# A change to a kernel

A Trainium2 kernel in Tile. Each change is traced through the code before it is run; then its result is given, and at the end why.

## The inputs

From the reference program:

~~~python
D_MODEL = 1024
BATCH = 1
SEQ = 1024
DEPTH = 1
MIX_WIDTH = D_MODEL
ATTN_WIDTH = MIX_WIDTH // 2
POOL_WIDTH = MIX_WIDTH - ATTN_WIDTH
HEAD_DIM = 64
N_HEADS = ATTN_WIDTH // HEAD_DIM
POOL_WINDOWS = (2, 4, 8, 16)
N_POOL_GROUPS = len(POOL_WINDOWS)
POOL_GROUP = POOL_WIDTH // N_POOL_GROUPS
D_FF = 4 * D_MODEL
PLE_DIM = 256
Q_BLOCK = 128
LN_EPS = 1e-5
RMS_EPS = 1e-6
DN_ALPHA = float((2 * DEPTH) ** 0.25)
DN_BETA = float((8 * DEPTH) ** -0.25)
PROJ_WIDTH = 3 * ATTN_WIDTH + POOL_WIDTH
kernel_name = "hymba_stickbreak_pool_deepnorm"
_first_inputs = setup_inputs
_narrow_inputs = setup_inputs
~~~

The reference program's inputs, by name, type and shape:

~~~text
x: float32 [1, 1024, 1024]
p: float32 [1, 1, 1024, 256]
emb_ln_g: float32 [1024]
emb_ln_b: float32 [1024]
w_in: float32 [1, 1024, 2048]
attn_out_g: float32 [1, 512]
w_pool: float32 [1, 4, 128, 128]
pool_scale: float32 [1, 512]
w_out: float32 [1, 1024, 1024]
ln1_g: float32 [1, 1024]
ln1_b: float32 [1, 1024]
w_up: float32 [1, 1024, 4096]
w_down: float32 [1, 4096, 1024]
ln2_g: float32 [1, 1024]
ln2_b: float32 [1, 1024]
w_ple: float32 [1, 256, 1024]
w_ple_gate: float32 [1, 1024, 1024]
ln3_g: float32 [1, 1024]
ln3_b: float32 [1, 1024]
~~~

## The kernel

This version passes the check below. Parts that the changes do not touch are left out, as marked.

~~~python
from contextlib import ExitStack
import concourse.bass as bass
import concourse.tile as tile
from concourse import mybir
from concourse.masks import make_identity
from concourse._compat import with_exitstack
F32 = mybir.dt.float32
F32R = mybir.dt.float32r
AF = mybir.ActivationFunctionType
ALU = mybir.AluOpType
AX = mybir.AxisListType
PSUM = bass.MemoryType.PSUM
DRAM = bass.MemoryType.DRAM
P = 128
S = 1024
D = 1024
NT = S // P
NK = D // P
CH = 512
NH = 8
HD = 64
FF = 4096
NF = FF // P
WINDOWS = (2, 4, 8, 16)
PAD = 16
ALPHA = float(2 ** 0.25)
LN_EPS = 1e-5
RMS_EPS = 1e-6
@with_exitstack
def hymba_layer(ctx: ExitStack, tc: tile.TileContext, x, p, emb_g, emb_b, w_in, attn_g, w_pool,
                pool_scale, w_out, ln1_g, ln1_b, w_up, w_down, ln2_g, ln2_b, w_ple, w_gate,
                ln3_g, ln3_b, out):
    nc = tc.nc
    V, A, G, T = nc.vector, nc.scalar, nc.gpsimd, nc.tensor
    x, out, p = x[0], out[0], p[0, 0]
    w_in, w_pool, w_out, w_up, w_down = w_in[0], w_pool[0], w_out[0], w_up[0], w_down[0]
    w_ple, w_gate = w_ple[0], w_gate[0]
    const = ctx.enter_context(tc.tile_pool(name="const", bufs=1))
    small = ctx.enter_context(tc.tile_pool(name="small", bufs=4))
    sb = ctx.enter_context(tc.tile_pool(name="sb", bufs=1))
    pspool = ctx.enter_context(tc.tile_pool(name="ps", bufs=1, space=PSUM))
    dram = ctx.enter_context(tc.tile_pool(name="dram", bufs=1, space=DRAM))
    BUFS = {"X": 8, "K": 14, "ra": 6, "at": 4, "VS": 3, "DG": 1, "wr": 2, "wt": 4}
    def slot(tag, name, dt=F32):
        return sb.tile([P, 1024], dt, name=name, tag=tag, bufs=BUFS[tag])
    def big(name):
        return sb.tile([P, 2048], F32R, name=name, tag="X", bufs=BUFS["X"])
    def bank(tag, name="bk"):
        return pspool.tile([P, CH], F32, name=name, tag=tag, bufs=2)
    def split(src, h, l, eng=None):
        A.copy(out=h, in_=src)
        (eng or V).tensor_tensor(out=l, in0=src, in1=h.bitcast(F32), op=ALU.subtract)
    def mm3(ps, lh, ll, rh, rl, start, stop, **kw):
        T.matmul(ps, lhsT=lh, rhs=rh, start=start, stop=False, **kw)
        T.matmul(ps, lhsT=lh, rhs=rl, start=False, stop=False, **kw)
        T.matmul(ps, lhsT=ll, rhs=rh, start=False, stop=stop, **kw)
    def load(dst, src):
        nc.sync.dma_start(out=dst, in_=src)
    def load_split(src, h, l, shape=None, eng=None):
        raw = slot("wr", "wraw")
        load(raw.rearrange(*shape[:1], **shape[1]) if shape else raw, src)
        split(raw, h, l, eng)
    def load_rows(tag, vec, name):
        t = slot(tag, name)
        load(t, vec.unsqueeze(0).broadcast_to([P, D]))
        return t
    def col_block(w, c0):
        h, l = slot("wt", "wh", F32R), slot("wt", "wl", F32R)
        sh = ("p (k c) -> p k c", dict(c=P))
        load_split(w[:, c0:c0 + P].rearrange("(k p) c -> p k c", p=P), h, l, sh)
        return h.rearrange(sh[0], **sh[1]), l.rearrange(sh[0], **sh[1])
    def norm_stats(src, tag="", st=None):
        if st is None:
            st = small.tile([P, 2, 6], F32, name="st", tag="st" + tag)
            for n in range(2):
                V.bn_stats(out=st[:, n, :], in_=src[:, n * CH:(n + 1) * CH])
        mv = small.tile([P, 2], F32, name="mv", tag="mv" + tag)
        V.bn_aggr(out=mv, in_=st)
        var = small.tile([P, 1], F32, name="var", tag="var" + tag)
        V.tensor_scalar_add(out=var, in0=mv[:, 1:2], scalar1=LN_EPS)
        rs = small.tile([P, 1], F32, name="rs", tag="rs" + tag)
        G.tensor_tensor(out=rs, in0=var, in1=mhalf[:, 0:1], op=ALU.pow)
        return mv, rs
    def norm_apply(src, dst, g, b, stats, done=None):
        mv, rs = stats
        parts = [slice(0, CH), slice(CH, D)] if done else [slice(0, D)]
        for cs in parts:
            V.scalar_tensor_tensor(out=dst[:, cs], in0=src[:, cs], scalar=mv[:, 0:1],
                                   in1=g[:, cs], op0=ALU.subtract, op1=ALU.mult)
        for cs in parts:
            V.scalar_tensor_tensor(out=dst[:, cs], in0=dst[:, cs], scalar=rs, in1=b[:, cs],
                                   op0=ALU.mult, op1=ALU.add)
            if done:
                done(cs)
    def layer_norm(src, dst, g, b, tag="", st=None, done=None):
        norm_apply(src, dst, g, b, norm_stats(src, tag, st), done)
    def transposed(src, tags, k0, n):
        tp = bank(tags, "tp")
        for j in range(n):
            T.transpose(tp[:, j * P:(j + 1) * P], src[:, (k0 + j) * P:(k0 + j + 1) * P], ident)
        return tp[:, 0:n * P].rearrange("p (k t) -> p k t", t=P)
    ident = const.tile([P, P], F32, name="ident")
    make_identity(nc, ident)
    mhalf = const.tile([P, 16], F32, name="mhalf")
    V.memset(mhalf, -0.5)
    rc = const.tile([P, 16], F32, name="rc")
    for i in range(16):
        V.memset(rc[:, i:i + 1], 1.0 / (i + 1))
    hm = const.tile([P, 2], F32, name="hm")
# ... lines 110 to 112 left out
    eps = const.tile([P, 1], F32, name="eps")
    V.memset(eps, RMS_EPS)
    osc = const.tile([P, NK], F32, name="osc")
    xspill = dram.tile([NT, P, D], F32, name="xspill")
    xh = [[big("xh").rearrange("p (k t) -> p k t", t=CH) for _ in range(2)] for _ in range(2)]
    xl = [[big("xl").rearrange("p (k t) -> p k t", t=CH) for _ in range(2)] for _ in range(2)]
    def x_ap(parts, k, c):
        return parts[c][k // 4][:, k % 4, :]
    wv, xt, xn = [], {}, {}
    for kk in range(4):
        wv.append((slot("at" if kk < 2 else "ra", "wvh", F32R),
                   slot("at" if kk < 2 else "ra", "wvl", F32R)))
    vspill = dram.tile([NT, P, D], F32, name="vspill")
    mspill = dram.tile([NK, P, S], F32, name="mspill")
    def fetch0(i):
        xt[i] = slot("K", "xt")
        load(xt[i], x[i * P:(i + 1) * P, :])
    def fetch_wv(kk):
        load_split(w_in[kk * 256:(kk + 1) * 256, 1024:1536]
                   .rearrange("(k p) c -> p k c", p=P), *wv[kk],
                   ("p (k c) -> p k c", dict(c=CH)), G if kk else V)
    def norm0(i):
        xn[i] = slot("K", "xn")
        layer_norm(xt[i], xn[i], g0, b0)
        ts = slice(i % 4 * P, (i % 4 + 1) * P)
        for q in range(2):
            tp = transposed(xn[i], "b4", 4 * q, 4)
            split(tp, xh[i // 4][q][:, :, ts], xl[i // 4][q][:, :, ts])
    def values(i):
        ts = slice(i % 4 * P, (i % 4 + 1) * P)
        pv = bank("b0", "pv")
        for k in range(NK):
            wh, wl = wv[k // 2]
            cs = slice(k % 2 * CH, (k % 2 + 1) * CH)
            mm3(pv, x_ap(xh, k, i // 4)[:, ts], x_ap(xl, k, i // 4)[:, ts], wh[:, cs], wl[:, cs],
                k == 0, k == NK - 1)
        vst = slot("ra", "vst", F32R)
        parts = vst.rearrange("p (h w d) -> p h w d", w=2, d=HD)
        split(pv.rearrange("p (h d) -> p h d", d=HD), parts[:, :, 0, :], parts[:, :, 1, :])
        load(vspill[i], vst.bitcast(F32))
    class Stream:
        def __init__(self):
            self.parts, self.names, self.due, self.rate = [], [], 0.0, 0.0
        def add(self, steps, name=None):
            self.parts.append(steps)
            self.names.append(name)
        def run(self, n):
            while n > 0 and self.parts:
                if next(self.parts[0], None) is None:
                    self.parts.pop(0)
                    self.names.pop(0)
                else:
                    n -= 1
        def share(self, amount):
            self.due += amount * self.rate
            self.run(int(self.due))
            self.due -= int(self.due)
        def until(self, name):
            while name in self.names:
                self.run(1)
        def finish(self):
            self.run(1 << 30)
# ... lines 175 to 181 left out
    def fetch(c0):
        if c0 not in loaded:
            loaded[c0] = col_block(w_in, c0)
    def proj_chunk(c0, c, evacuate):
        fetch(c0)
        wh, wl = loaded[c0]
        pq = bank("b0", "pq")
        for k in range(NK):
            mm3(pq, wh[:, k, :], wl[:, k, :], x_ap(xh, k, c), x_ap(xl, k, c),
                k == 0, k == NK - 1)
            if k == 1 and blocks.index(c0) + 1 < len(blocks):
                fetch(blocks[blocks.index(c0) + 1])
            if k == NK - 1:
                evacuate(slice(c * CH, (c + 1) * CH), pq)
            yield True
    def queries_keys(pr):
        t = {}
        def q_out(cs, pq):
            if "qs" not in t:
                t["qs"] = [slot("K", "qs", F32R) for _ in range(2)]
            for j in range(2):
                r, r2, qs = rows[j], rows[1 - j], t["qs"][j]
                A.copy(out=qs[r, cs], in_=pq[r])
                V.tensor_tensor(out=qs[r2, cs], in0=pq[r], in1=qs.bitcast(F32)[r, cs],
                                op=ALU.subtract)
        def k_out(cs, pq):
            if "kl" not in t:
                t["kl"] = [slot("K", "kl", F32R) for _ in range(2)]
                t["kh"] = [slot("K", "kh", F32R) for _ in range(2)]
                for j in range(2):
                    G.memset(t["kl"][j].bitcast(F32)[rows[1 - j], :], 0.0)
            for j in range(2):
                r, kh = rows[j], t["kh"][j]
                hf = kh.bitcast(F32)
                A.copy(out=kh[r, cs], in_=pq[r])
                V.tensor_tensor(out=t["kl"][j][r, cs], in0=pq[r], in1=hf[r, cs], op=ALU.subtract)
                nc.sync.dma_start(out=hf[rows[1 - j], cs], in_=hf[r, cs])
# ... lines 219 to 222 left out
    def head_parts(t, j):
        return t["qs"][j], t["kh"][j], t["kl"][j]
    pspill = dram.tile([NT, P, D], F32, name="pspill")
    def embed_start(half):
        praw = slot("VS", "praw").rearrange("p (i e) -> p i e", e=256)
        load(praw, p[half * CH:(half + 1) * CH, :].rearrange("(i q) e -> q i e", q=P))
        if half == 0:
            for k in range(2):
                pw.append((slot("K", "pwh", F32R), slot("K", "pwl", F32R)))
                load_split(w_ple[k * P:(k + 1) * P, :], *pw[k])
        ph, pl = [slot("K", nm, F32R).rearrange("p (k t) -> p k t", t=CH) for nm in ("ph", "pl")]
        for i in range(4):
            ts = slice(i * P, (i + 1) * P)
            split(transposed(praw[:, i, :], "b6", 0, 2), ph[:, :, ts], pl[:, :, ts])
        pt.append((ph, pl))
    def embed(i):
        ts = slice(i % 4 * P, (i % 4 + 1) * P)
        ph, pl = pt[i // 4]
        pe = slot("wt" if i < 4 else "VS", "pe")
        for c in range(2):
            cs = slice(c * CH, (c + 1) * CH)
            ps = bank("b2", "pe")
            for k in range(2):
                mm3(ps, ph[:, k, ts], pl[:, k, ts], pw[k][0][:, cs], pw[k][1][:, cs],
                    k == 0, k == 1)
            A.copy(out=pe[:, cs], in_=ps)
        embedded[i] = pe
    def leave_embed(i):
        load(pspill[i], embedded[i])
# ... lines 252 to 254 left out
    def leave0(i):
        load(xspill[i], xn[i])
    with tc.manual_schedule(engines={mybir.EngineType.SP}):
# ... lines 258 to 295 left out
    V.tensor_copy(out=diag[:, S - P:S], in_=ident)
    oraw = {}
    RATES = (0.37, 0.6)
    AHEAD = 3
    def head_values(pr, j):
        vs, h = slot("VS", "vs", F32R), 2 * pr + j
        load(vs.bitcast(F32).rearrange("p (t d) -> p t d", d=P),
             vspill[:, :, h * P:(h + 1) * P].rearrange("t p d -> p t d"))
        return vs.rearrange("p (t d) -> p t d", d=P)
    class Tile:
        def __init__(self, pr, j, t):
            self.pr, self.j, self.t, self.n = pr, j, t, (t + 1) * P
# ... lines 308 to 326 left out
        V.tensor_tensor_scan(out=rr[:, 0:n][:, ::-1], data0=rr[:, 0:n][:, ::-1],
                             data1=diag[:, S - n:S][:, ::-1], initial=0.0,
                             op0=ALU.mult, op1=ALU.add)
        G.tensor_tensor(out=aa[:, 0:n - 1], in0=aa[:, 0:n - 1], in1=rr[:, 1:n], op=ALU.mult)
# ... lines 331 to 346 left out
    def gather(k):
# ... lines 348 to 354 left out
        ob = small.tile([HD, 2 * P], F32, name="ob", bufs=2)
        A.copy(out=ob, in_=o[HD:P, 0:2 * P])
        if k.pr not in oraw:
            oraw[k.pr] = slot("K", "oraw")
        V.tensor_tensor(out=oraw[k.pr][rows[k.j], (k.t - 1) * P:(k.t + 1) * P],
                        in0=o[0:HD, 0:2 * P], in1=ob, op=ALU.add)
    def rms_square(pr):
        sq[pr] = slot("ra", "sq")
        A.activation(out=sq[pr], in_=oraw[pr], func=AF.Square)
    def rms_stats(pr):
        pm = bank("b6", "pm")[:, 0:2 * NT]
        for i in range(NT):
            T.matmul(pm[:, 2 * i:2 * i + 2], lhsT=sq[pr][:, i * P:(i + 1) * P], rhs=hm,
                     start=True, stop=True)
        rs = small.tile([P, 2 * NT], F32, name="rms", bufs=2)
        A.activation(out=rs, in_=pm, func=AF.Identity, bias=eps)
        G.tensor_tensor(out=rs, in0=rs, in1=mhalf, op=ALU.pow)
        ms[pr] = slot("K", "ms")
        G.tensor_copy(out=ms[pr].rearrange("p (n d) -> p n d", d=HD),
                      in_=rs.unsqueeze(2).broadcast_to([P, 2 * NT, HD]))
    def rms_apply(pr, c):
        cs = slice(c * CH, (c + 1) * CH)
        pb = bank("b6", "pb")
        for i in range(4):
            T.transpose(pb[:, i * P:(i + 1) * P],
                        ms[pr][:, (4 * c + i) * P:(4 * c + i + 1) * P], ident)
        V.scalar_tensor_tensor(out=oraw[pr][:, cs], in0=oraw[pr][:, cs],
                               scalar=osc[:, pr:pr + 1], in1=pb, op0=ALU.mult, op1=ALU.mult)
        if pr < 3 and c:
            load(mspill[pr], oraw[pr])
    pooled = {}
    def pool_steps(g):
        t = {}
        def u_out(cs, pq):
            if not t:
                t["h"], t["l"] = slot("K", "uh", F32R), slot("K", "ul", F32R)
            split(pq, t["h"][:, cs], t["l"][:, cs])
        return [proj_chunk(1536 + g * P, c, u_out) for c in range(2)] + [pool_group(g, t)]
    def pool_group(g, t):
        uh, ul = t["h"], t["l"]
        w = WINDOWS[g]
        wpr = small.tile([P, P], F32, name="wpr", bufs=1)
        load(wpr, w_pool[g])
        wph = small.tile([P, P], F32R, name="wph", bufs=1)
        wpl = small.tile([P, P], F32R, name="wpl", bufs=1)
        split(wpr, wph, wpl)
        y = slot("K", "y")
        for c in range(2):
            cs = slice(c * CH, (c + 1) * CH)
            pp = bank("b0", "pp")
            mm3(pp, wph, wpl, uh[:, cs], ul[:, cs], True, True)
            A.activation(out=y[:, cs], in_=pp, func=AF.Identity, scale=osc[:, 4 + g:5 + g])
            yield True
        s, n = y, 1
        while n < w:
            s2 = slot("K", "s2")
            G.tensor_tensor(out=s2[:, n:], in0=s[:, n:], in1=s[:, 0:S - n], op=ALU.add)
            A.copy(out=s2[:, 0:n], in_=s[:, 0:n])
            s, n = s2, 2 * n
        d = pooled[g] = slot("K", "pooled")
        V.scalar_tensor_tensor(out=d, in0=s, scalar=1.0 / w, in1=y, op0=ALU.mult,
                               op1=ALU.subtract)
        e = small.tile([P, 16], F32, name="e", bufs=2)
        V.tensor_tensor(out=e[:, 0:w - 1], in0=s[:, 0:w - 1], in1=rc[:, 0:w - 1], op=ALU.mult)
        V.tensor_tensor(out=d[:, 0:w - 1], in0=e[:, 0:w - 1], in1=y[:, 0:w - 1],
                        op=ALU.subtract)
        if g:
            load(mspill[4 + g], d)
    sq, ms = {}, {}
    tiles = [Tile(pr, j, t) for pr in range(4) for j in range(2) for t in range(NT)]
    groups = [pool_steps(g) for g in (3, 2, 1, 0)]
    for g in range(4):
        fill.add(groups[g][0])
        if g:
            fill.add(groups[g - 1][2])
        fill.add(groups[g][1])
    fill.add(groups[3][2])
    later = {}
    with tc.manual_schedule(engines={mybir.EngineType.PE}):
        for n in range(-AHEAD, len(tiles)):
            if n >= 0:
                k = tiles[n]
                turn(k)
            if n + AHEAD < len(tiles):
                ahead = tiles[min(n + AHEAD + 1, len(tiles) - 1)]
                if ahead.j == 0 and ahead.t % 4 == 0:
                    fill.until((ahead.pr, ahead.t // 4))
                weigh(tiles[n + AHEAD])
            fill.rate = RATES[0] if n < 48 else RATES[1]
            if n < 0:
                fill.run(3)
            else:
# ... lines 447 to 449 left out
                for f, *args in later.pop(n, ()):
                    f(*args)
                if k.j == 1 and k.t == NT - 1:
                    rms_square(k.pr)
                    later.setdefault(n + 2, []).append((rms_stats, k.pr))
# ... lines 455 to 460 left out
        rms_apply(3, 1)
    mixh, mixl = {}, {}
    NG = NF // 2
    korder = (7, 6, 5, 4, 0, 1, 2, 3)
    def mix(k):
        both = big("mix")
        mixh[k], mixl[k] = both[:, 0:S], both[:, S:2 * S]
        raw = pooled[0] if k == 4 else oraw[3] if k == 3 else None
        if raw is None:
            raw = slot("K", "mraw")
            load(raw, mspill[k])
        split(raw, mixh[k], mixl[k])
    OPS = {"p1": ("a11", "b11"), "p2": ("a12", "b21"), "p3": ("s4", "b22"), "p4": ("a22", "t4"),
           "p5": ("s1", "t1"), "p6": ("s2", "t2"), "p7": ("s3", "t3")}
    L, R = slice(0, CH), slice(CH, S)
    def tt(eng, o, i0, i1, op=ALU.subtract):
        eng.tensor_tensor(out=o, in0=i0, in1=i1, op=op)
    xb = {}
    def x_pair(name):
        xb[name] = [[slot("K", name + w, F32R).rearrange("p (k t) -> p k t", t=CH)
                     for _ in range(2)] for w in "hl"]
    def x_op(name, k):
        h, l = xb[name]
        if name[0] == "t":
            return h[:, k, :], l[:, k, :]
        return h[k // 2][:, k % 2, :], l[k // 2][:, k % 2, :]
    def x_split(name, tp, ts):
        h, l = xb[name]
        for m in range(2):
            split(tp[:, 2 * m:2 * m + 2, :], h[m][:, :, ts], l[m][:, :, ts])
    xval = {}
    tokens = "p (k t) -> p k t"
    def normed(i, tps):
        t = i % 4
        ts = slice(t * P, (t + 1) * P)
        xval[i] = slot("ra" if i < 6 else "K", "xval")
        if i < 4:
            for cs, name, tp in zip((L, R), ("b11", "b21"), tps):
                A.copy(out=xval[i][:, cs].rearrange(tokens, t=P), in_=tp)
                x_split(name, tp, ts)
            return
        x_sum("t1", t, tps)
        x_sum("t2", t, tps)
        if i > 5:
            x_parts("t2", t)
        x_split("b22", tps[1], ts)
    def x_sum(name, t, tps=None, eng=V):
        b11, b21, t1, t2 = [xval[i][:, cs] for i in (t, t + 4) for cs in (L, R)]
        v = lambda u: u.rearrange(tokens, t=P)
        if name == "t1":
            tt(V, v(t1), tps[0], v(b11))
        elif name == "t2":
            tt(V, v(t2), tps[1], v(t1))
        elif name == "t3":
            tt(eng, b11, t2, b11)
        else:
            tt(eng, b21, b21, t2)
    def x_parts(name, t, eng=V):
        if name not in xb:
            xb[name] = [big(name + w).rearrange(tokens, t=CH) for w in "hl"]
        b11, b21, t1, t2 = [xval[i][:, cs] for i in (t, t + 4) for cs in (L, R)]
        ts = slice(t * P, (t + 1) * P)
        split({"t1": t1, "t2": t2, "t3": b11, "t4": b21}[name].rearrange(tokens, t=P),
              xb[name][0][:, :, ts], xb[name][1][:, :, ts], eng)
    wraw, wop = {}, {}
    def up_load(g, f):
        wraw[g, f] = slot("wr" if f == 0 else "DG", "uraw")
        load(wraw[g, f].rearrange("p (k c) -> p k c", c=P),
             w_up[:, (2 * g + f) * P:(2 * g + f + 1) * P].rearrange("(k p) c -> p k c", p=P))
    def up_high(g, names, val, tag):
        h, l = slot(tag, "uh", F32R), slot(tag, "ul", F32R)
        A.copy(out=h, in_=val)
        for name, cs in zip(names, (L, R)):
            wop[g, name] = h[:, cs], l[:, cs]
        return lambda: tt(V, l, val, h.bitcast(F32))
    lows = {}
    def up_first_high(g, tag="at"):
        lows[g, 0] = up_high(g, ("a11", "a12"), wraw[g, 0], tag)
    def up_s21(g):
        r1, r2 = wraw[g, 0], wraw[g, 1]
        s21 = wraw[g, 2] = slot("VS", "s21")
        tt(V, s21[:, R], r2[:, L], r2[:, R], ALU.add)
        tt(V, s21[:, L], s21[:, R], r1[:, L])
    def up_s21_high(g):
        lows[g, 1] = up_high(g, ("s2", "s1"), wraw[g, 2], "wt")
    def up_s3(g):
        tt(V, wraw[g, 1][:, L], wraw[g, 0][:, L], wraw[g, 1][:, L])
    def up_s3_high(g):
        lows[g, 2] = up_high(g, ("s3", "a22"), wraw[g, 1], "wt")
    def up_s4(g):
        tt(V, wraw[g, 0][:, R], wraw[g, 0][:, R], wraw[g, 2][:, L])
    def up_s4_high(g):
        both = slot("VS", "s4", F32R)
        wop[g, "s4"] = both[:, L], both[:, R]
        val = wraw[g, 0][:, R]
        A.copy(out=both[:, L], in_=val)
        lows[g, 3] = lambda: tt(V, both[:, R], val, both.bitcast(F32)[:, L])
    hspill = dram.tile([NG, P, 7 * CH], F32, name="hspill")
    tspill = dram.tile([NG, P, 4 * CH], F32, name="tspill")
    rspill = dram.tile([NT, P, D], F32, name="rspill")
    dsum = {}
    def down_fetch(g):
        dsum[g] = [slot("K", "draw") for _ in range(2)]
        for f in range(2):
            load(dsum[g][f], w_down[(2 * g + f) * P:(2 * g + f + 1) * P, :])
    def down_sums(g):
        r = dsum[g]
        tt(G, r[0][:, L], r[0][:, R], r[0][:, L])
        tt(G, r[0][:, R], r[1][:, R], r[0][:, R])
        tt(G, r[1][:, R], r[1][:, R], r[0][:, L])
        tt(G, r[1][:, L], r[1][:, L], r[1][:, R])
    def down_out(g):
        for n, (f, cs) in enumerate(((1, R), (0, L), (0, R), (1, L))):
            load(tspill[g, :, n * CH:(n + 1) * CH], dsum[g][f][:, cs])
    hid, ups = {}, {}
    def hidden(g, n):
        if (g, n) not in hid:
            hid[g, n] = slot("ra", "hid%d" % n)
        return hid[g, n]
    def square(o):
        A.activation(out=o, in_=o, func=AF.Square)
    def relu2(o, src=None):
        A.activation(out=o, in_=o if src is None else src, func=AF.Relu)
        square(o)
    def quarter(g, name):
        n, cs = {"a11": (0, L), "a12": (0, R), "s2": (1, L), "s1": (1, R), "s4": (2, L),
                 "s3": (2, R), "a22": (3, L), "a21": (3, R)}[name]
        return hidden(g, n)[:, cs]
    def up(g, name):
        a, b = OPS[name]
        wh, wl = wop[g, a]
        ab = "b4" if g % 2 == 0 else "b0"
        key = {"p5": "B", "p3": "B", "p2": "C"}.get(name, "A")
        first = name in ("p1", "p5", "p2")
        if first:
            ups[g, key] = bank("b2" if key == "B" else ab, "pu")
        for k in range(4):
            xh1, xl1 = x_op(b, k)
            ks = slice(k * P, (k + 1) * P)
            mm3(ups[g, key], wh[:, ks], wl[:, ks], xh1, xl1, first and k == 0, True,
                skip_group_check=not first or k > 0)
    def keep(g, name):
        A.copy(out=quarter(g, name), in_=ups[g, "A"])
    def take(g, name, key):
        o = quarter(g, name)
        tt(V, o, ups[g, key], o, ALU.add)
    def hidden_sums(g, n):
        q = lambda name: quarter(g, name)
        if n == 0:
            tt(V, q("s1"), q("a21"), q("a22"), ALU.add)
            tt(V, q("s2"), q("s1"), q("a11"))
        else:
            tt(V, q("s4"), q("a12"), q("s2"))
            tt(V, q("s3"), q("a11"), q("a21"))
    def hidden_out(g, n):
        load(hspill[g, :, n * S:min(n * S + S, 7 * CH)],
             hidden(g, n)[:, L] if n == 3 else hidden(g, n))
    g1 = load_rows("VS", ln1_g[0], "g1")
    b1 = load_rows("VS", ln1_b[0], "b1")
    x_pair("b11")
    x_pair("b21")
    xr = {}
    accs = ("b0", "b2", "b4")
    engines = {"V": V, "G": G}
    takes = ("VVVVVVVV", "GVGVGVGV", "GGGGGGVG")
    for i in range(3):
        xr[i] = slot("at", "xr")
        load(xr[i], xspill[i])
    for r0 in range(0, NT, 3):
        tiles = range(r0, min(NT, r0 + 3))
        acc = {(i, c): bank(accs[i - r0], "acc") for i in tiles for c in range(2)}
        if r0 == 3:
            x_pair("b22")
        for n, k in enumerate(korder):
            wh, wl = slot("wt", "wh", F32R), slot("wt", "wl", F32R)
            load_split(w_out[k * P:(k + 1) * P, :], wh, wl, eng=engines[takes[r0 // 3][n]])
            if r0 == 0:
                mix(k)
            for i in tiles:
                ts = slice(i * P, (i + 1) * P)
                for c in range(2):
                    cs = slice(c * CH, (c + 1) * CH)
                    mm3(acc[i, c], mixh[k][:, ts], mixl[k][:, ts], wh[:, cs], wl[:, cs],
                        n == 0, n == NK - 1)
        if r0 + 3 >= NT:
            for name in ("t2", "t1", "t3", "t4"):
                for t in range(2):
                    if name > "t2":
                        x_sum(name, t)
                    if name < "t4":
                        x_parts(name, t)
            up_load(0, 0)
            up_load(1, 0)
            up_load(0, 1)
            up_first_high(0)
            lows[0, 0]()
            up_first_high(1, "wt")
            up_s21(0)
            break
        for i in tiles:
            for c in range(2):
                cs = slice(c * CH, (c + 1) * CH)
                V.scalar_tensor_tensor(out=xr[i][:, cs], in0=xr[i][:, cs], scalar=ALPHA,
                                       in1=acc[i, c], op0=ALU.mult, op1=ALU.add)
            layer_norm(xr[i], xr[i], g1, b1)
            tps = [transposed(xr[i], "b6", 4 * q, 4) for q in range(2)]
            normed(i, tps)
            load(rspill[i], xr[i])
            if i + 3 < NT:
                xr[i + 3] = slot("at", "xr")
                load(xr[i + 3], xspill[i + 3])
    ET = mybir.EngineType
    with tc.manual_schedule(engines={ET.PE, ET.DVE, ET.Activation, ET.Pool}):
        stats = {}
        for i in (6, 7):
            for c in range(2):
                cs = slice(c * CH, (c + 1) * CH)
                V.scalar_tensor_tensor(out=xr[i][:, cs], in0=xr[i][:, cs], scalar=ALPHA,
                                       in1=acc[i, c], op0=ALU.mult, op1=ALU.add)
            stats[i] = norm_stats(xr[i])
        lows[1, 0]()
        up(0, "p1")
        up(0, "p2")
        norm_apply(xr[6], xr[6], g1, b1, stats[6])
        for t in range(2):
            x_parts("t4", t)
        keep(0, "a11")
        take(0, "a11", "C")
        up(1, "p1")
        keep(1, "a11")
        up_s21_high(0)
        relu2(quarter(0, "a11"))
        norm_apply(xr[7], xr[7], g1, b1, stats[7])
        up(1, "p2")
        tps = [transposed(xr[6], "b6", 4 * q, 4) for q in range(2)]
        normed(6, tps)
        lows[0, 1]()
        tps = [transposed(xr[7], "b2", 4 * q, 4) for q in range(2)]
        normed(7, tps)
        for i in (6, 7):
            load(rspill[i], xr[i])
        for t in (2, 3):
            x_sum("t4", t, eng=G)
            x_parts("t1", t)
        take(1, "a11", "C")
        up_s3(0)
        up_s3_high(0)
        for t in (2, 3):
            x_sum("t3", t)
            x_parts("t3", t)
        lows[0, 2]()
        relu2(quarter(1, "a11"))
        for t in (2, 3):
            x_parts("t4", t, G)
        up_s4(0)
        up_s4_high(0)
        lows[0, 3]()
        down_fetch(0)
    NS = NG // 2
    stages = (("p1", "p2"), ("p6", "p5"), ("p3", "p7"), ("p4",))
    raws = (("at", "at"), ("K", "wr"), ("wt", "wt"), ("ra", "at"))
    draw, dop, dlow = {}, {}, {}
    def down_load(s, j, q):
        g = 2 * s + q
        for side in range(2):
            raw = draw[g, j, side] = slot(raws[j][q], "draw%d" % j)
            w1, w2 = [w_down[(2 * g + f) * P:(2 * g + f + 1) * P, :] for f in range(2)]
            if side == 0:
                load(raw[:, 0:CH if j == 3 else S], hspill[g, :, j * S:min(j * S + S, 7 * CH)])
            elif j == 1:
                load(raw, tspill[g, :, 0:2 * CH])
            else:
                t3, t4 = tspill[g, :, 2 * CH:3 * CH], tspill[g, :, 3 * CH:4 * CH]
                for cs, src in zip((L, R), ((w1[:, L], w2[:, L]), None, (w2[:, R], t3),
                                            (t4,))[j]):
                    load(raw[:, cs], src)
    def down_high(s, j, q):
        g = 2 * s + q
        for side in range(2):
            raw = draw[g, j, side]
            if j == 3:
                both = slot("K", "dop", F32R)
                h, l, raw = both[:, L], both[:, R], raw[:, L]
            elif j == 2:
                h, l = slot("K", "doph", F32R), slot("K", "dopl", F32R)
            else:
                both = big("dop")
                h, l = both[:, 0:S], both[:, S:2 * S]
            A.copy(out=h, in_=raw)
            if side:
                tt(G, l, raw, h.bitcast(F32))
            else:
                dlow[g, j] = l, raw, h.bitcast(F32)
            for name, cs in zip(stages[j], (L, R)):
                dop[g, OPS[name][side]] = h[:, cs], l[:, cs]
    def down_low(s, j, q):
        tt(V, *dlow[2 * s + q, j])
    xtags = ["DG", "VS", "VS", "VS", "ra", "ra", "ra", "ra"]
    xres = {}
    def fetch_rows(i):
        xres[i] = slot(xtags[i], f"xres{i}")
        load(xres[i], rspill[i])
    ALL = {ET.PE, ET.DVE, ET.Activation, ET.Pool, ET.SP}
    started = set()
    def into(r, t, c, src):
        i, cs = 4 * r + t, slice(c * CH, (c + 1) * CH)
        if (i, c) in started:
            V.tensor_tensor(out=xres[i][:, cs], in0=xres[i][:, cs], in1=src, op=ALU.add)
        else:
            started.add((i, c))
            V.scalar_tensor_tensor(out=xres[i][:, cs], in0=xres[i][:, cs], scalar=ALPHA,
                                   in1=src, op0=ALU.mult, op1=ALU.add)
    takers = {"p1": (0, 0), "p6": (0, 1), "p7": (1, 1), "p4": (1, 0), "p5": (1, 1), "p3": (0, 1),
              "p2": (0, 0)}
    sums = {}
    def down(s, name, t):
        a, b = OPS[name]
        ts = slice(t * P, (t + 1) * P)
        first = name in ("p1", "p5", "p2")
        key = "A" if name in ("p1", "p6", "p7", "p4") else "C" if name == "p2" else "B"
        if first:
            sums[t, key] = bank("b0" if key == "C" or key == "B" and t > 1 else
                                "b6" if key == "B" else "b2" if t < 2 else "b4", "pd")
        ps = sums[t, key]
        for q in range(2):
            (ah, al), (bh, bl) = dop[2 * s + q, a], dop[2 * s + q, b]
            mm3(ps, ah[:, ts], al[:, ts], bh, bl, first and q == 0, True,
                skip_group_check=not first or q > 0)
        r, c = takers[name]
        into(r, t, c, ps)
    SEQ = [("p1", t) for t in range(4)]
    SEQ += [(name, t) for t in range(4) for name in ("p2", "p6")]
    SEQ += [(name, t) for name in ("p5", "p3", "p7", "p4") for t in range(4)]
    PLAN = {0: [("h", 0, 2, 0)], 1: [("d", 1, 1, 0)], 2: [("l", 0, 2, 0), ("d", 1, 0, 0)],
            3: [("h", 0, 2, 1), ("d", 1, 1, 1)], 5: [("l", 0, 2, 1)], 7: [("h", 0, 3, 0)],
# ... lines 796 to 801 left out
    FIRST = {6: [("h", 0, 2, 0)], 8: [("l", 0, 2, 0), ("h", 0, 2, 1)], 10: [("l", 0, 2, 1)],
             12: [("h", 0, 3, 0), ("d", 1, 0, 0)], 13: [("l", 0, 3, 0)],
             14: [("h", 0, 3, 1), ("d", 1, 1, 0)], 15: [("l", 0, 3, 1), ("d", 1, 0, 1)],
             16: [("h", 1, 0, 0)], 17: [("d", 1, 1, 1)], 18: [("l", 1, 0, 0)],
             20: [("h", 1, 0, 1), ("d", 1, 2, 0)], 21: [("l", 1, 0, 1)],
             22: [("h", 1, 1, 0)], 23: [("d", 1, 2, 1)], 24: [("l", 1, 1, 0)],
             25: [("h", 1, 1, 1), ("d", 1, 3, 0)], 26: [("d", 1, 3, 1)], 27: [("l", 1, 1, 1)]}
    def beside(s, n):
        plan = (PLAN if s else FIRST).get(n, ())
        for what, nx, j, q in plan:
            if s + nx < NS:
                acts[what](s + nx, j, q)
    with tc.manual_schedule(engines=ALL):
        for g in range(NG):
            n1, n2 = g + 1 if g + 1 < NG else None, g + 2 if g + 2 < NG else None
            m = g if g < 4 else g + 1
            up(g, "p6")
            keep(g, "a21")
            if g:
                relu2(quarter(g - 1, "a21"))
                up_s4_high(g)
                lows[g, 2]()
                if n1:
                    lows[n1, 0]()
            if n1:
                up_load(n1, 1)
                down_sums(m)
            else:
                for i in range(3):
                    fetch_rows(i)
                down_load(0, 1, 0)
            up(g, "p5")
            if g:
                lows[g, 3]()
                hidden_sums(g - 1, 0)
                hidden_out(g - 1, 1)
            if n2:
                up_load(n2, 0)
            if not n1:
                down_high(0, 0, 0)
                down_load(0, 1, 1)
            up(g, "p7")
            keep(g, "a22")
            take(g, "a22", "B")
            if g:
                hidden_sums(g - 1, 1)
# ... lines 848 to 850 left out
            if m + 1 < NG:
                down_fetch(m + 1)
            if not n1:
                down_low(0, 0, 0)
                relu2(quarter(g, "a22"))
                down_high(0, 0, 1)
            if n1:
                if g:
                    up(n1, "p1")
                    keep(n1, "a11")
                relu2(quarter(g, "a22"))
                up_s21(n1)
                if g:
                    up(n1, "p2")
                    take(n1, "a11", "C")
                up_s21_high(n1)
                if not n2:
                    for q in range(2):
                        down_load(0, 0, q)
            up(g, "p4")
            relu2(quarter(g, "a12"), ups[g, "A"])
            hidden_out(g, 0)
            hidden_out(g, 3)
            if g == 3:
                down_sums(4)
            if n1:
                if g:
                    relu2(quarter(n1, "a11"))
                lows[n1, 1]()
                up_s3(n1)
            else:
                down_low(0, 0, 1)
                down_high(0, 1, 0)
            up(g, "p3")
            take(g, "a21", "B")
            if n1:
                up_s4(n1)
                up_s3_high(n1)
                if n2:
                    up_first_high(n2)
            else:
                down_low(0, 1, 0)
# ... lines 893 to 895 left out
            if g == 3:
                down_out(4)
                down_fetch(5)
        for s in range(NS - 1):
            for n, (name, t) in enumerate(SEQ):
                down(s, name, t)
                if s == 0:
                    g = NG - 1
                    if n == 0:
                        relu2(quarter(g, "a21"))
                        down_low(0, 1, 1)
                        down_load(0, 2, 1)
# ... lines 908 to 910 left out
                    if n == 2:
                        for i in range(4, NT):
                            fetch_rows(i)
                    if n == 3:
# ... lines 915 to 917 left out
    gw, graw = [], []
    tags = iter(["at"] * 4 + ["wt"] * 4)
    g2 = load_rows("K", ln2_g[0], "g2")
    b2 = load_rows("K", ln2_b[0], "b2")
    def gate_rest(k):
        h, l = gw[k]
        G.tensor_tensor(out=l, in0=graw[k], in1=h.bitcast(F32), op=ALU.subtract)
    def gate_weights(k):
        if k < 4:
            gw.append((slot(next(tags), "gwh", F32R), slot(next(tags), "gwl", F32R)))
        else:
            both = big("gw")
            gw.append((both[:, 0:D], both[:, D:2 * D]))
        graw.append(slot("ra" if k % 4 < 2 else "wr", "graw"))
        load(graw[k], w_gate[k * P:(k + 1) * P, :])
        A.copy(out=gw[k][0], in_=graw[k])
    for k in range(4):
        gate_weights(k)
        gate_rest(k)
    x2 = {}
    def norm2(i):
        layer_norm(xres[i], xres[i], g2, b2, "2")
    def turn2(i):
        both = big("x2")
        x2[i] = [both[:, w * S:(w + 1) * S].rearrange("p (k t) -> p k t", t=P) for w in range(2)]
        tps = [transposed(xres[i], "b0", 4 * q, 4) for q in range(2)]
        for q, tp in enumerate(tps):
            A.copy(out=x2[i][0][:, 4 * q:4 * q + 4, :], in_=tp)
        return tps
    def rest2(i, tps):
        for q, tp in enumerate(tps):
            ks = slice(4 * q, 4 * q + 4)
            V.tensor_tensor(out=x2[i][1][:, ks, :], in0=tp, in1=x2[i][0].bitcast(F32)[:, ks, :],
                            op=ALU.subtract)
    def gate(i, sg, pe, cs, c, eng):
        (xh2, xl2) = x2[i]
        pg = bank("b6" if c % 2 else "b4", "pg")[:, 0:cs.stop - cs.start]
        for k in range(NK):
            mm3(pg, xh2[:, k, :], xl2[:, k, :], gw[k][0][:, cs], gw[k][1][:, cs],
                k == 0, k == NK - 1)
        A.activation(out=sg[:, cs], in_=pg, func=AF.Sigmoid)
        eng.tensor_tensor(out=sg[:, cs], in0=sg[:, cs], in1=pe[:, cs], op=ALU.mult)
    def merge(i, sg, cs):
        V.scalar_tensor_tensor(out=xres[i][:, cs], in0=xres[i][:, cs], scalar=ALPHA,
                               in1=sg[:, cs], op0=ALU.mult, op1=ALU.add)
    def store(i, cs):
        load(out[i * P:(i + 1) * P, cs], xres[i][:, cs])
    halves = (slice(0, CH), slice(CH, D))
    quarters = [slice(c, c + 256) for c in range(0, D, 256)]
    with tc.manual_schedule(engines={mybir.EngineType.PE, mybir.EngineType.DVE}):
# ... lines 968 to 974 left out
        with tc.manual_schedule(engines={mybir.EngineType.Pool}):
# ... lines 976 to 1008 left out
        st = small.tile([P, 4, 6], F32, name="st", tag="st4")
        for c, cs in enumerate(quarters):
# ... lines 1011 to 1014 left out
_INS = ['x', 'p', 'emb_ln_g', 'emb_ln_b', 'w_in', 'attn_out_g', 'w_pool', 'pool_scale', 'w_out',
        'ln1_g', 'ln1_b', 'w_up', 'w_down', 'ln2_g', 'ln2_b', 'w_ple', 'w_ple_gate',
        'ln3_g', 'ln3_b']
_OUTS = [((1, 1024, 1024), 'float32')]
def kernel(**inputs):
# ... lines 1020 to 1026 left out
    for name in _INS:
        a = _np.ascontiguousarray(inputs[name])
        arrays[f"in_{name}_dram"] = a
        args.append(nc.dram_tensor(f"in_{name}_dram", a.shape, _mybir.dt.from_np(a.dtype), kind="ExternalInput").ap())
    for i, (shape, dtype) in enumerate(_OUTS):
        dt = _mybir.dt.from_np(_np.dtype(dtype))
        args.append(nc.dram_tensor(f"out_{i}_dram", shape, dt, kind="ExternalOutput").ap())
# ... lines 1034 to 1039 left out
~~~

## The check

Each version is built for the chip and then run in the instruction-level simulator with its race detector on. The run must end, and the outputs must be finite and agree with the reference within bounds. A version can fail by a data race, a semaphore race, a deadlock, NaN or inf, wrong values, a read of memory that it has not written, or a refusal by the build. The simulator fills memory that was never written with NaN and refuses most reads of bytes that still belong to an earlier tile. Tile gives a tile its slot at its first write; tiles of one tag take their slots in the order in which the code first writes them, while other ready work may be reordered; a deadlock over slots is found when the kernel is built.

## Change 1, to the kernel above

~~~diff
--- before.py
+++ after.py
@@ -56,8 +56,8 @@
         T.matmul(ps, lhsT=ll, rhs=rh, start=False, stop=stop, **kw)
     def load(dst, src):
         nc.sync.dma_start(out=dst, in_=src)
-    def load_split(src, h, l, shape=None, eng=None):
-        raw = slot("wr", "wraw")
+    def load_split(src, h, l, shape=None, eng=None, raw=None):
+        raw = slot("wr", "wraw") if raw is None else raw
         load(raw.rearrange(*shape[:1], **shape[1]) if shape else raw, src)
         split(raw, h, l, eng)
     def load_rows(tag, vec, name):
@@ -501,9 +501,8 @@
             return
         x_sum("t1", t, tps)
         x_sum("t2", t, tps)
-        if i > 5:
-            x_parts("t2", t)
-        x_split("b22", tps[1], ts)
+        if i < 6:
+            x_split("b22", tps[1], ts)
     def x_sum(name, t, tps=None, eng=V):
         b11, b21, t1, t2 = [xval[i][:, cs] for i in (t, t + 4) for cs in (L, R)]
         v = lambda u: u.rearrange(tokens, t=P)
@@ -515,16 +514,24 @@
             tt(eng, b11, t2, b11)
         else:
             tt(eng, b21, b21, t2)
-    def x_parts(name, t, eng=V):
+    def x_part(name, t):
         if name not in xb:
             xb[name] = [big(name + w).rearrange(tokens, t=CH) for w in "hl"]
         b11, b21, t1, t2 = [xval[i][:, cs] for i in (t, t + 4) for cs in (L, R)]
         ts = slice(t * P, (t + 1) * P)
-        split({"t1": t1, "t2": t2, "t3": b11, "t4": b21}[name].rearrange(tokens, t=P),
-              xb[name][0][:, :, ts], xb[name][1][:, :, ts], eng)
+        val = {"t1": t1, "t2": t2, "t3": b11, "t4": b21}[name].rearrange(tokens, t=P)
+        return val, xb[name][0][:, :, ts], xb[name][1][:, :, ts]
+    def x_high(name, *ts):
+        for t in ts:
+            val, h, l = x_part(name, t)
+            A.copy(out=h, in_=val)
+    def x_low(name, *ts, eng=V):
+        for t in ts:
+            val, h, l = x_part(name, t)
+            tt(eng, l, val, h.bitcast(F32))
     wraw, wop = {}, {}
     def up_load(g, f):
-        wraw[g, f] = slot("wr" if f == 0 else "DG", "uraw")
+        wraw[g, f] = slot("DG" if f else "wr" if g else "VS", "uraw")
         load(wraw[g, f].rearrange("p (k c) -> p k c", c=P),
              w_up[:, (2 * g + f) * P:(2 * g + f + 1) * P].rearrange("(k p) c -> p k c", p=P))
     def up_high(g, names, val, tag):
@@ -532,13 +539,13 @@
         A.copy(out=h, in_=val)
         for name, cs in zip(names, (L, R)):
             wop[g, name] = h[:, cs], l[:, cs]
-        return lambda: tt(V, l, val, h.bitcast(F32))
+        return lambda eng=V: tt(eng, l, val, h.bitcast(F32))
     lows = {}
     def up_first_high(g, tag="at"):
         lows[g, 0] = up_high(g, ("a11", "a12"), wraw[g, 0], tag)
     def up_s21(g):
         r1, r2 = wraw[g, 0], wraw[g, 1]
-        s21 = wraw[g, 2] = slot("VS", "s21")
+        s21 = wraw[g, 2] = slot("VS" if g else "wr", "s21")
         tt(V, s21[:, R], r2[:, L], r2[:, R], ALU.add)
         tt(V, s21[:, L], s21[:, R], r1[:, L])
     def up_s21_high(g):
@@ -586,19 +593,20 @@
         n, cs = {"a11": (0, L), "a12": (0, R), "s2": (1, L), "s1": (1, R), "s4": (2, L),
                  "s3": (2, R), "a22": (3, L), "a21": (3, R)}[name]
         return hidden(g, n)[:, cs]
-    def up(g, name):
+    def up(g, name, cols=slice(0, CH)):
         a, b = OPS[name]
         wh, wl = wop[g, a]
         ab = "b4" if g % 2 == 0 else "b0"
         key = {"p5": "B", "p3": "B", "p2": "C"}.get(name, "A")
         first = name in ("p1", "p5", "p2")
-        if first:
+        if first and cols.start == 0:
             ups[g, key] = bank("b2" if key == "B" else ab, "pu")
         for k in range(4):
             xh1, xl1 = x_op(b, k)
             ks = slice(k * P, (k + 1) * P)
-            mm3(ups[g, key], wh[:, ks], wl[:, ks], xh1, xl1, first and k == 0, True,
-                skip_group_check=not first or k > 0)
+            mm3(ups[g, key][:, cols], wh[:, ks], wl[:, ks], xh1[:, cols], xl1[:, cols],
+                first and k == 0 and cols.start == 0, True,
+                skip_group_check=not first or k > 0 or cols.start > 0)
     def keep(g, name):
         A.copy(out=quarter(g, name), in_=ups[g, "A"])
     def take(g, name, key):
@@ -622,7 +630,7 @@
     xr = {}
     accs = ("b0", "b2", "b4")
     engines = {"V": V, "G": G}
-    takes = ("VVVVVVVV", "GVGVGVGV", "GGGGGGVG")
+    takes = ("VVVVVVVV", "GVGVGVGV", "GGVGGGVG")
     for i in range(3):
         xr[i] = slot("at", "xr")
         load(xr[i], xspill[i])
@@ -631,31 +639,35 @@
         acc = {(i, c): bank(accs[i - r0], "acc") for i in tiles for c in range(2)}
         if r0 == 3:
             x_pair("b22")
+        final = r0 + 3 >= NT
+        if final:
+            up_load(0, 0)
+            up_load(0, 1)
+            up_first_high(0)
+        wo = {}
         for n, k in enumerate(korder):
-            wh, wl = slot("wt", "wh", F32R), slot("wt", "wl", F32R)
-            load_split(w_out[k * P:(k + 1) * P, :], wh, wl, eng=engines[takes[r0 // 3][n]])
+            wo[k] = slot("wt", "wh", F32R), slot("wt", "wl", F32R)
+            raw = None
+            if final and n > 5:
+                raw = sb.tile([P, 2048], F32, name="wraw2", tag="X", bufs=BUFS["X"])[:, 0:D]
+            load_split(w_out[k * P:(k + 1) * P, :], *wo[k], eng=engines[takes[r0 // 3][n]],
+                       raw=raw)
             if r0 == 0:
                 mix(k)
+            if final and n == NK - 2:
+                continue
             for i in tiles:
-                ts = slice(i * P, (i + 1) * P)
-                for c in range(2):
-                    cs = slice(c * CH, (c + 1) * CH)
-                    mm3(acc[i, c], mixh[k][:, ts], mixl[k][:, ts], wh[:, cs], wl[:, cs],
-                        n == 0, n == NK - 1)
-        if r0 + 3 >= NT:
-            for name in ("t2", "t1", "t3", "t4"):
-                for t in range(2):
-                    if name > "t2":
-                        x_sum(name, t)
-                    if name < "t4":
-                        x_parts(name, t)
-            up_load(0, 0)
+                for m in (n - 1, n) if final and n == NK - 1 else (n,):
+                    km, ts = korder[m], slice(i * P, (i + 1) * P)
+                    wh, wl = wo[km]
+                    for c in range(2):
+                        cs = slice(c * CH, (c + 1) * CH)
+                        mm3(acc[i, c], mixh[km][:, ts], mixl[km][:, ts], wh[:, cs], wl[:, cs],
+                            m == 0, m == NK - 1)
+        if final:
+            x_high("t2", 0, 1)
+            x_low("t2", 0, 1)
             up_load(1, 0)
-            up_load(0, 1)
-            up_first_high(0)
-            lows[0, 0]()
-            up_first_high(1, "wt")
-            up_s21(0)
             break
         for i in tiles:
             for c in range(2):
@@ -669,53 +681,6 @@
             if i + 3 < NT:
                 xr[i + 3] = slot("at", "xr")
                 load(xr[i + 3], xspill[i + 3])
-    ET = mybir.EngineType
-    with tc.manual_schedule(engines={ET.PE, ET.DVE, ET.Activation, ET.Pool}):
-        stats = {}
-        for i in (6, 7):
-            for c in range(2):
-                cs = slice(c * CH, (c + 1) * CH)
-                V.scalar_tensor_tensor(out=xr[i][:, cs], in0=xr[i][:, cs], scalar=ALPHA,
-                                       in1=acc[i, c], op0=ALU.mult, op1=ALU.add)
-            stats[i] = norm_stats(xr[i])
-        lows[1, 0]()
-        up(0, "p1")
-        up(0, "p2")
-        norm_apply(xr[6], xr[6], g1, b1, stats[6])
-        for t in range(2):
-            x_parts("t4", t)
-        keep(0, "a11")
-        take(0, "a11", "C")
-        up(1, "p1")
-        keep(1, "a11")
-        up_s21_high(0)
-        relu2(quarter(0, "a11"))
-        norm_apply(xr[7], xr[7], g1, b1, stats[7])
-        up(1, "p2")
-        tps = [transposed(xr[6], "b6", 4 * q, 4) for q in range(2)]
-        normed(6, tps)
-        lows[0, 1]()
-        tps = [transposed(xr[7], "b2", 4 * q, 4) for q in range(2)]
-        normed(7, tps)
-        for i in (6, 7):
-            load(rspill[i], xr[i])
-        for t in (2, 3):
-            x_sum("t4", t, eng=G)
-            x_parts("t1", t)
-        take(1, "a11", "C")
-        up_s3(0)
-        up_s3_high(0)
-        for t in (2, 3):
-            x_sum("t3", t)
-            x_parts("t3", t)
-        lows[0, 2]()
-        relu2(quarter(1, "a11"))
-        for t in (2, 3):
-            x_parts("t4", t, G)
-        up_s4(0)
-        up_s4_high(0)
-        lows[0, 3]()
-        down_fetch(0)
     NS = NG // 2
     stages = (("p1", "p2"), ("p6", "p5"), ("p3", "p7"), ("p4",))
     raws = (("at", "at"), ("K", "wr"), ("wt", "wt"), ("ra", "at"))
@@ -760,6 +725,7 @@
     def fetch_rows(i):
         xres[i] = slot(xtags[i], f"xres{i}")
         load(xres[i], rspill[i])
+    ET = mybir.EngineType
     ALL = {ET.PE, ET.DVE, ET.Activation, ET.Pool, ET.SP}
     started = set()
     def into(r, t, c, src):
@@ -812,12 +778,99 @@
             if s + nx < NS:
                 acts[what](s + nx, j, q)
     with tc.manual_schedule(engines=ALL):
+        stats, tps = {}, {}
+        def finish_rows(i):
+            for c in range(2):
+                cs = slice(c * CH, (c + 1) * CH)
+                V.scalar_tensor_tensor(out=xr[i][:, cs], in0=xr[i][:, cs], scalar=ALPHA,
+                                       in1=acc[i, c], op0=ALU.mult, op1=ALU.add)
+            stats[i] = norm_stats(xr[i])
+        def b22_parts(i, w):
+            ts = slice(i % 4 * P, (i % 4 + 1) * P)
+            h, l = xb["b22"]
+            for m in range(2):
+                src, hm_ = tps[i][1][:, 2 * m:2 * m + 2, :], h[m][:, :, ts]
+                if w == 0:
+                    A.copy(out=hm_, in_=src)
+                else:
+                    tt(V, l[m][:, :, ts], src, hm_.bitcast(F32))
+        H0, H1 = slice(0, CH // 2), slice(CH // 2, CH)
+        up_s21(0)
+        lows[0, 0]()
+        x_sum("t3", 0, eng=G)
+        x_sum("t4", 0, eng=G)
+        up_first_high(1, "wt")
+        x_high("t1", 0, 1)
+        x_high("t3", 0)
+        x_high("t4", 0)
+        up_s21_high(0)
+        finish_rows(6)
+        x_low("t3", 0, eng=G)
+        x_low("t4", 0, eng=G)
+        up(0, "p1")
+        lows[1, 0]()
+        x_low("t1", 0)
+        finish_rows(7)
+        lows[0, 1]()
+        x_low("t1", 1, eng=G)
+        keep(0, "a11")
+        up(0, "p2")
+        norm_apply(xr[6], xr[6], g1, b1, stats[6])
+        up(1, "p1")
+        keep(1, "a11")
+        take(0, "a11", "C")
+        norm_apply(xr[7], xr[7], g1, b1, stats[7])
+        up(1, "p2")
+        x_sum("t3", 1, eng=G)
+        x_sum("t4", 1, eng=G)
+        up(0, "p6", H0)
+        tps[6] = [transposed(xr[6], "b6", 4 * q, 4) for q in range(2)]
+        normed(6, tps[6])
+        x_high("t2", 2)
+        b22_parts(6, 0)
+        up(0, "p5", H0)
+        tps[7] = [transposed(xr[7], tag, 4 * q, 4) for q, tag in enumerate(("b2", "b4"))]
+        normed(7, tps[7])
+        x_high("t2", 3)
+        x_low("t2", 2)
+        b22_parts(7, 0)
+        x_low("t2", 3)
+        for t in (2, 3):
+            x_sum("t4", t, eng=G)
+        x_high("t1", 2, 3)
+        b22_parts(7, 1)
+        up_s3(0)
+        x_low("t1", 2, 3)
+        up(0, "p6", H1)
+        keep(0, "a21")
+        up_s3_high(0)
+        x_high("t3", 1)
+        x_low("t3", 1, eng=G)
+        for t in (2, 3):
+            x_sum("t3", t)
+        lows[0, 2]()
+        x_high("t3", 2, 3)
+        x_high("t4", 2, 3)
+        x_low("t3", 2, 3)
+        x_high("t4", 1)
+        up(0, "p5", H1)
+        x_low("t4", 1, 2, 3, eng=G)
+        take(1, "a11", "C")
+        up_s4(0)
+        relu2(quarter(0, "a11"))
+        b22_parts(6, 1)
+        up_s4_high(0)
+        lows[0, 3]()
+        relu2(quarter(1, "a11"))
+        down_fetch(0)
+        for i in (6, 7):
+            load(rspill[i], xr[i])
         for g in range(NG):
             n1, n2 = g + 1 if g + 1 < NG else None, g + 2 if g + 2 < NG else None
             m = g if g < 4 else g + 1
-            up(g, "p6")
-            keep(g, "a21")
             if g:
+                up(g, "p6")
+                keep(g, "a21")
                 relu2(quarter(g - 1, "a21"))
                 up_s4_high(g)
                 lows[g, 2]()
@@ -830,8 +883,8 @@
                 for i in range(3):
                     fetch_rows(i)
                 down_load(0, 1, 0)
-            up(g, "p5")
             if g:
+                up(g, "p5")
                 lows[g, 3]()
                 hidden_sums(g - 1, 0)
                 hidden_out(g - 1, 1)
~~~

### Trace

1. The diff, in order.
- `load_split` gains a `raw` argument.
- `normed` drops `x_parts("t2")` and, for i > 5, the b22 split.
- `x_parts` becomes `x_high` and `x_low`.
- `up_load(0, 0)` moves from tag wr to VS, and `s21` of g = 0 from VS to wr.
- The `up_high` closure takes an engine.
- `up` takes `cols`.
- `takes` changes.
- The final w_out pass puts two raws in tag X and defers the n = 6 matmuls.
- The old four-engine block goes. A new prologue stands inside the `ALL` block, so SP is also in code order.
- p6 and p5 of g = 0 leave the loop.
- `ET` moves.

2. `load_split`. The call passes `*wo[k]` as h and l, then `eng` and `raw` by keyword. `raw` is `[:, 0:D]` of a `[P, 2048]` F32 tile, the same byte size as `big`. The load writes all 1024 columns before `split` reads them, so no byte is read unwritten.

3. Final pass, tiles 6 and 7. For n = 0..5 the inner loop is `(n,)`; n = 6 hits `continue`; n = 7 runs m = 6, 7 from `wo[korder[m]]`. Start is m == 0 and stop m == 7, so all eight k are summed once. Does wt (4) suffice? n = 6 takes the pair of n = 4, n = 7 that of n = 5, and both were consumed by matmuls already written. It suffices.

4. Tag X (8) is full of mix tiles when `wraw2` is first written. Can it get a slot? `mixh[korder[0]]` has its last reader at n = 0 of this pass, `korder[1]` at n = 1. Neither waits on n = 6 or 7. After that come t2h, t2l, t1h, t3h, t4h, t3l, t4l, t1l: eight tiles, with every mix and both raws released by the end of the pass. No cycle arises.

5. VS (3): g1, b1 and now wraw[0,0]. `up_s4_high(0)` wants another slot; `norm_apply(xr[7], ...)`, the last reader of g1 and b1, stands earlier. `s21` of g = 1 then takes the other. wr (2): wraw[1,0] and s21(0). `up_load(2, 0)` needs one, and s21(0) is last read in `up_s4(0)`, in the prologue. DG (1): wraw[0,1] is last read in `lows[0, 2]()`, before `up_load(1, 1)`.

6. Tag ra (6) is held entirely by xval[0..5], and `keep(0, "a11")` now comes much earlier, with t = 1 unfinished. Is a slot free? For t = 0, written before it: `x_sum` t3 and t4, highs of t1, t3, t4, lows of t3, t4 on Pool, low of t1 on Vector, and t2 high and low ahead of the block. xval[0] and xval[4] thus have no later reader, giving exactly two slots: hidden(0,0) and, at `keep(1, "a11")`, hidden(1,0). The next is hidden(0,3) at `keep(0, "a21")`. xval[1] is still read later by t3 and t4 of t = 1, but xval[5] is last read by `x_sum("t3", 1, eng=G)` and `x_sum("t4", 1, eng=G)`, above it, its t1 lows being earlier still. One slot, just in time. Later hidden tiles find xval[1..3] released.

7. wt in the prologue: uh(1), s2h(0), ul(1), s2l(0) fill the four after the final matmuls. `up_s3_high(0)` wants two while s2/s1 are still needed by `up(0, "p5", H1)`. uh(1) and ul(1) were last read in `up(1, "p2")`, earlier; both are released. `up_s21_high(1)` takes the s2/s1 pair after p5. K (14): b11, b21, b22 hold 12 and xval[6], xval[7] two. `down_fetch(0)` takes those last two after t1 low, t2 low and t3, t4 sums of t = 2, 3, all earlier in code. SP, blocked there, delays only the rspill stores and later loads; nothing that releases those slots needs SP. at (4): uh0, ul0, xr[6], xr[7]; `up_first_high(2)` gets the first pair, released by `up(0, "p2")`.

8. PSUM. b4 holds ups[0,"A"] (live to p4) and ups[0,"C"]. The second transpose of row 7 asks for a third b4 tile. C is last read by `take(0, "a11", "C")`, written earlier on Vector, so C's slot frees while A stays; slots come from free ones, not by rotation. b2: acc of tile 7 is released by `finish_rows(7)`; then B and tps[7][0] take the two. b6: both hold tps[6], and `b22_parts(6, 1)` reads late, yet no other b6 tile comes before it. b0: acc of tile 6 is read by `finish_rows(6)` before ups[1] A and C.

9. Split accumulation. p5 H0 starts with start=True at k = 0 over columns 0..255. The Trainium skill's PSUM page states that such a matmul clears the written-bits of the whole 2 KiB bank on its quadrants. Does H1, with no start, add stale data? Its bits were cleared and only H0's columns set again, so its first matmul overwrites and the rest add. p6 has no start and adds onto p1 in both halves. Between p1 and p6 H0 stands `keep(0, "a11")`; `keep(0, "a21")` follows H1. `skip_group_check` is true for H1. Nothing between the halves starts a group in B's bank, since tps[7][0] sits in the other b2 slot.

10. Operand coverage. p6 H0 reads t2 of t = 0, 1: both parts ahead of the block. p5 H0 reads t1 of 0, 1: highs, then low 0 on Vector and low 1 on Pool, earlier. p6 H1 reads t2 of 2, 3: highs and lows present. p5 H1: `x_low("t1", 2, 3)` precedes. p7 reads t3: high 0, 1, 2, 3; low 0, 1, (2, 3). p4 reads t4: high 0, (2, 3), 1; low 0, then 1, 2, 3. p3 reads b22: rows 4, 5 split in `normed`, rows 6, 7 by `b22_parts` with w = 0 and 1 for each. Sums for t = 0..3 each occur once, after t2 exists and before their highs. `x_sum("t1", 2)` reads b11 before `x_sum("t3", 2)` overwrites it.

11. Weights. `up_s21(0)` does not change r1; `lows[0, 0]()` reads wraw[0,0] before `up_s4(0)` rewrites its right half. `up_s3(0)` follows s21. `lows[0, 1]()` precedes p6. `lows[1, 0]()` precedes `up(1, "p1")`. All good.

12. Legality. Every new Pool instruction reads SBUF xval and xb only; the PSUM sources in `b22_parts` go to Scalar and Vector, with one PSUM input each. The GPSIMD page's ban on PSUM is respected. `ET` is defined before `ALL`, and no earlier printed use remains.

13. Loop after the prologue: `if g:` guards p6, `keep` and p5, and the g = 0 work was done above; `up(0, "p7")`, `take(0, "a22", "B")`, p4 and p3 follow as needed. Lines 848-850 and 893-895 are left out and unchanged. `relu2` of a11 for g = 0 and 1 is in the prologue, after each `take`.

14. Weighing: cross-engine waits all point backward in code order, and each slot wait names a release written earlier. The riskiest new access is `keep(0, "a11")` into the full ra tag, closed by `x_low("t4", 0, eng=G)` and `x_low("t1", 0)`; next is p5 H1's startless half, closed by the bank-wide clear at H0. The forecast is a pass, with residual risk in slot order as the builder sees it.

Verdict before the run: it passes the check (chance of passing: 83 in 100).

### Result

The version passed the check. It also gave the right result on a Trainium2 chip.

## Why change 1 passed

A near version deadlocked:

~~~text
DeadlockException: Deadlock detected!
Tile hid3_4790 (needed by I-4791, InstTensorCopy from kernel.py::610) is waiting for a slot of tag 'ra' of pool 'sb' (bufs=6); all of that tag's slots are held by hid0_4658, hid0_4688, xval_4049, xval_4086, xval_4123, xval_4362.
Tile uraw_4847 (needed by I-4848, InstDMACopy from kernel.py::58) is waiting for a slot of tag 'DG' of pool 'sb' (bufs=1); all of that tag's slots are held by uraw_4446.
If the tiles on a line above must be live at the same time, raise bufs= for their tag or give some of them another tag.
  line 1081, in kernel: with _tile.TileContext(nc, schedule_with_timeline_sim=True) as tc:
~~~

From that version to this one (the hunks that bear on the fault; 3 others are left out):

~~~diff
--- before.py
+++ after.py
@@ -797,13 +797,21 @@
         H0, H1 = slice(0, CH // 2), slice(CH // 2, CH)
         up_s21(0)
+        lows[0, 0]()
+        x_sum("t3", 0, eng=G)
+        x_sum("t4", 0, eng=G)
+        up_first_high(1, "wt")
         x_high("t1", 0, 1)
-        up_first_high(1, "wt")
-        x_low("t1", 0, 1, eng=G)
+        x_high("t3", 0)
+        x_high("t4", 0)
+        up_s21_high(0)
         finish_rows(6)
-        up_s21_high(0)
+        x_low("t3", 0, eng=G)
+        x_low("t4", 0, eng=G)
         up(0, "p1")
+        lows[1, 0]()
+        x_low("t1", 0)
+        finish_rows(7)
         lows[0, 1]()
-        lows[1, 0](G)
-        finish_rows(7)
+        x_low("t1", 1, eng=G)
         keep(0, "a11")
         up(0, "p2")
@@ -814,13 +822,12 @@
         norm_apply(xr[7], xr[7], g1, b1, stats[7])
         up(1, "p2")
-        for t in (0, 1):
-            x_sum("t3", t, eng=G)
-        for t in (0, 1):
-            x_sum("t4", t, eng=G)
+        x_sum("t3", 1, eng=G)
+        x_sum("t4", 1, eng=G)
+        up(0, "p6", H0)
         tps[6] = [transposed(xr[6], "b6", 4 * q, 4) for q in range(2)]
-        up(0, "p6", H0)
         normed(6, tps[6])
         x_high("t2", 2)
         b22_parts(6, 0)
+        up(0, "p5", H0)
         tps[7] = [transposed(xr[7], tag, 4 * q, 4) for q, tag in enumerate(("b2", "b4"))]
         normed(7, tps[7])
@@ -839,6 +845,6 @@
         keep(0, "a21")
         up_s3_high(0)
-        x_high("t3", 0, 1)
-        x_low("t3", 0, 1, eng=G)
+        x_high("t3", 1)
+        x_low("t3", 1, eng=G)
         for t in (2, 3):
             x_sum("t3", t)
@@ -847,7 +853,7 @@
         x_high("t4", 2, 3)
         x_low("t3", 2, 3)
-        x_high("t4", 0, 1)
+        x_high("t4", 1)
         up(0, "p5", H1)
-        x_low("t4", 0, 1, 2, 3, eng=G)
+        x_low("t4", 1, 2, 3, eng=G)
         take(1, "a11", "C")
         up_s4(0)
~~~

The tightest place is `keep(0, "a21")`, the first write of hidden(0,3). Tag ra has 6 slots, all first held by xval[0..5], so three must be free by then, for hidden(0,0), hidden(1,0) and hidden(0,3).

In the near version `x_high("t3", 0, 1)` and `x_high("t4", 0, 1)` stood after that `keep`. Activation runs this block in code order, so the copy waited for a slot whose tile still had readers behind it on the same engine; the Pool lows, its last readers, waited in turn for those highs.

The message shows it: hid3_4790, needed by I-4791, waits on two hid0 tiles and four xval tiles. The four are likely xval[0..3], because xval[4] and xval[5] hold only t1 and t2 of t = 0 and 1, all read earlier. The DG line likely follows: wraw[0,1] is kept by `lows[0, 2]()`, which needs `up_s3_high(0)`, also behind the `keep`.

This version puts `x_high("t3", 0)`, `x_high("t4", 0)` and `x_low("t3", 0, eng=G)`, `x_low("t4", 0, eng=G)` before the first `keep`. xval[0], xval[4] and xval[5] are released without any later Activation work.

The rule comes from the code's order and the message: no reader of a slot's old tile, and nothing such a reader waits for, may stand behind the slot's waiter on an in-order engine.

The trace in hindsight. The forecast was right. Step 6 decided it: two slots from xval[0] and xval[4], then one from xval[5] for hidden(0,3), "just in time". The recount agrees. Step 14 ranked `keep(0, "a11")` first; the near version stopped at the a21 `keep`, which step 6 had also closed. The pass settles the slot-order doubt of step 14 for the build. Step 9's startless second half rests on the PSUM page's bank-wide clear. The correct chip result supports step 9.

To carry over. When instructions are reordered inside a block whose engines run in code order, count for each first write into a full tag which old tiles are released. Check that none of their readers, and nothing those readers wait for, stands behind that write on the same engine.
